# Two-layer network: gated linear recurrence, then banded attention with sinks

A Trainium2 kernel in raw Bass, and a series of changes to it. Each change is traced through the code, then its result is given.

Each layer projects normalised tokens through weights streamed by the sync engine into two raw slots. The scalar engine copies every projection operand into a high part, the vector or pool engine subtracts to get a low part, and the tensor engine adds three products per row into `proj_ps`. Layer A works head by head with level, state and output matmuls in `mix_ps`; layer B works pair by pair, each pair in four chunks of logits, softmax and values. The output projections run in 128-token tiles, some rows early while the last head or pair is finishing, and are then normalised and added to the residual. Nothing but program order on each engine and counting semaphores orders the engines, their PSUM banks and the reused slots.

## The inputs

The reference program's inputs, by name, type and shape:

~~~text
x: float32 [1, 1024, 1024]
norm_pre: float32 [2, 1024]
norm_post: float32 [2, 1024]
a_w_in: float32 [1, 1024, 4096]
a_lb_logits: float32 [1, 1024]
a_norm: float32 [1, 1024]
a_w_out: float32 [1, 1024, 1024]
b_w_in: float32 [1, 1024, 2304]
b_sinks: float32 [1, 16]
b_w_out: float32 [1, 1024, 1024]
~~~

## The kernel

This version passes the check below. Parts that the changes do not touch are left out, as marked.

~~~python
from collections import namedtuple
import numpy as np
import concourse.bass as bass
from concourse import mybir
F32 = mybir.dt.float32
F32R = mybir.dt.float32r
I32 = mybir.dt.int32
ALU = mybir.AluOpType
ACT = mybir.ActivationFunctionType
AX_X = mybir.AxisListType.X
P = 128
D = 1024
T = 1024
KB = D // P
X_SLOTS = 4
TB = T // P
HALF = 512
EPS = 1e-6
CHUNK = 64
NCH = T // CHUNK
NPAIR = NCH // 2
SUB = 16
HEADS = D // P
A_BLOCKS = 4
A_COLUMN = (D, 0, 3 * D, 2 * D)
DH = 64
KV = 2
NJ = 4
B_KV_BLOCKS = 2
GATE_COLUMN = D + 2 * KV * DH
MASKED = -1.0e30
FIRST_A = 0
FIRST_B = FIRST_A + A_BLOCKS * HEADS
EARLY = (HEADS - 1, 2 * (NJ - 1))
BLK_B = A_BLOCKS * HEADS
BLK_END = BLK_B + B_KV_BLOCKS + 4 * NJ
def build(nc, x, norm_pre, norm_post, a_w_in, a_lb_logits, a_norm, a_w_out, b_w_in, b_sinks,
# ... lines 38 to 46 left out
    KIB = 1024
# ... lines 48 to 128 left out
    ps = nc.alloc_psum_tensor("ps", [P, 8, HALF], F32)
# ... lines 130 to 156 left out
    S = namedtuple("Semaphores", names)(*(nc.alloc_semaphore(n) for n in names))
# ... lines 158 to 163 left out
    def low_part(layer, m):
        return (S.out_w_odd_lo if m % 2 else S.out_w_even_lo), 4 * layer + m // 2 + 1
# ... lines 166 to 172 left out
    def mixed_tile(t):
        return mixed[:, :, ds(t * P, P)]
# ... lines 175 to 185 left out
    with nc.Block() as block:
        @block.sync
        def _(sp):
            a_cols = a_w_in[0].rearrange("(k p) n -> p k n", p=P)
            b_cols = b_w_in[0].rearrange("(k p) n -> p k n", p=P)
            def load(slot, source, n):
                if not (isinstance(n, int) and n < 2):
                    sp.wait_ge(raw_loaded[slot], 16)
                    sp.wait_ge(S.lo_ready, n - 1)
                sp.dma_start(w_raw[:, slot], source).then_inc(raw_loaded[slot], 16)
            def a_head(h, first_block=0):
                for j in range(first_block, A_BLOCKS):
                    column = h * P + A_COLUMN[j]
                    if not first(h):
                        column = sp.snap(column)
                    load(j % 2, a_cols[:, :, ds(column, P)], h * A_BLOCKS + (FIRST_A + j))
            def out_weights(layer, w, w_raw_place):
                for m in range(KB):
                    half, k = m // 4, m % 4 * 2
                    if m == 0:
                        sp.wait_ge(S.last_half, (HEADS, HEADS + NJ)[layer])
                    elif half and k == 0:
                        sp.wait_ge(S.block_done, (BLK_B, BLK_END)[layer])
                    sp.dma_start(out_part(w_raw_place, m),
# ... lines 210 to 232 left out
        def _(pool):
# ... lines 234 to 238 left out
                pool.dma_start(gn_col[:], a_norm[0].rearrange("(h p) -> p h", p=P))\
                    .then_inc(S.const_loaded, 16)
                for blk in range(2):
                    pool.dma_start(sink[blk * DH:(blk + 1) * DH],
                                   b_sinks[0].rearrange("(j b e) -> b j e", j=NJ, b=2)[blk]
                                   .partition_broadcast(DH)).then_inc(S.const_loaded, 16)
            for t in range(X_SLOTS, TB):
                pool.wait_ge(S.in_scaled, t - X_SLOTS + 1)
                pool.dma_start(x_in[:, t % X_SLOTS], x[0, t * P:(t + 1) * P, :]).then_inc(x_in_loaded[t], 16)
            pool.memset(ones[:], 1.0 / P).then_inc(S.ones_set, 1)
            for t in (k1, k2, q1, scores):
                pool.memset(t[:], 0.0).then_inc(S.zeros_set, 1)
            def low_weights(layer, raw, w_hi, w_lo):
                for m in range(1, KB, 2):
                    pool.wait_ge(S.out_w_hi, KB * layer + m + 1)
                    pool.tensor_tensor(out_part(w_lo, m), out_part(raw, m), out_part(w_hi, m).bitcast(F32),
                                       ALU.subtract).then_inc(S.out_w_odd_lo, 1)
            low_weights(0, woA_raw, woA_hi, woA_lo)
            pool.wait_ge(S.mixed_ready, HEADS)
            pool.dma_start(gain_post[:], gain_row(norm_post, 0)).then_inc(S.gains_loaded, 16)
            pool.dma_start(gain_pre[:], gain_row(norm_pre, 1)).then_inc(S.gains_loaded, 16)
            def load_resid(source, layer, t, slot):
                pool.wait_ge(S.mix_lo_ready, t + (TB * layer + 1))
                pool.dma_start(mixed_tile(t), row_tile(source, t)).then_inc(resid_loaded[slot], 16)
            def store(target, layer, t, stored):
                pool.wait_ge(S.x1_ready, t + (TB * layer + 1))
                pool.dma_start(row_tile(target, t), mixed_tile(t)).then_inc(stored, 16)
            for slot in range(2):
                load_resid(x, 0, slot, slot)
            with pool.Fori(1, TB // 2) as i:
                for slot in range(2):
                    load_resid(x, 0, i * 2 + slot, slot)
                    store(x1_store, 0, i * 2 + (slot - 2), S.resid_stored)
            for t in range(TB - 2, TB):
                store(x1_store, 0, t, S.resid_stored)
            pool.wait_ge(S.out_tile_done, TB)
            pool.memset(q_even[:], 0.0).then_inc(S.zeroB_set, 1)
            pool.memset(q_odd[:], 0.0).then_inc(S.zeroB_set, 1)
# ... lines 277 to 321 left out
        def _(pe):
            def turn(src, dst):
                for k in range(KB):
                    last = pe.transpose(dst[:, k * P:(k + 1) * P], src[:, k * P:(k + 1) * P], ident[:])
                return last
            def three_pass(dst, w_hi, w_lo, v_hi, v_lo, start, stop):
                pe.matmul(dst, w_hi, v_hi, start=start, stop=False)
                pe.matmul(dst, w_lo, v_hi, start=False, stop=False)
                return pe.matmul(dst, w_hi, v_lo, start=False, stop=stop)
            def project(slot, half, h_hi, h_lo, rows=range(KB)):
                toks = slice(half * HALF, (half + 1) * HALF)
                for k in rows:
                    last = three_pass(proj_ps[slot][:, half, :], split_hi[:, slot, k, :], split_lo[:, slot, k, :],
                                      h_hi[:, k, toks], h_lo[:, k, toks], k == 0, k == KB - 1)
                return last
            pe.wait_ge(S.ident_loaded, 16)
            def turn_in(t):
                pe.wait_ge(S.in_scaled, t + 1)
                turn(x_scaled[:, t % 2], mix_flat[t % 2]).then_inc(S.in_turned, 1)
            for t in range(TB // 2 + 1):
                turn_in(t)
            for j in range(2):
                pe.wait_ge(S.lo_ready, j + 1)
                pe.wait_ge(S.in_lo_ready, TB // 2)
                project(j, 0, hA_hi, hA_lo)
                for t in ((TB // 2 + 1, TB // 2 + 2), (TB - 1,))[j]:
                    turn_in(t)
            pe.wait_ge(S.in_lo_ready, TB)
            for j in range(2):
                project(j, 1, hA_hi, hA_lo).then_inc(S.block_done, 1)
            pe.wait_ge(S.ones_set, 1)
            pe.wait_ge(S.zeros_set, 4)
            def turn_values(p):
                pe.wait_ge(S.val_ready, p + 1)
                turn(val, mix_flat[0]).then_inc(S.val_turned, 1)
            def turn_keys(p):
                pe.wait_ge(S.k_dec_ready, p + 1)
                turn(k_dec, mix_flat[1]).then_inc(S.k_dec_turned, 1)
# ... lines 360 to 364 left out
            def level3(p):
                pe.wait_ge(S.q3_ready, p + 1)
                pe.wait_ge(S.k3_ready, p + 1)
                pe.wait_ge(S.val_tok_ready, p + 1)
                level(k3, q3, mix_flat[0], S.level3_done)
            def updates(p):
                pe.wait_ge(S.val_tok_ready, p + 1)
                pe.wait_ge(S.k_dec_tok_ready, p + 1)
                for r in range(NPAIR - 1):
                    cols = slice(r * P, (r + 1) * P)
                    last = pe.matmul(mix_flat[1][:, cols], k_dec[:, cols], val[:, cols], start=True, stop=True)
                last.then_inc(S.update_done, 1)
            def level2(p):
                pe.wait_ge(S.k2_ready, p + 1)
                pe.wait_ge(S.level3_kept, p + 1)
                level(k2, q3, mix_flat[0], S.level2_done)
            def level1(p):
                pe.wait_ge(S.k1_ready, p + 1)
                pe.wait_ge(S.q1_ready, p + 1)
                pe.wait_ge(S.state_step, p * (NPAIR - 1) + (NPAIR - 1))
                level(k1, q1, mix_flat[1], S.level1_done)
            def level0(p):
                pe.wait_ge(S.k_dec_a_ready, p + 1)
                pe.wait_ge(S.q_dec_b_ready, p + 1)
                pe.wait_ge(S.level2_kept, p + 1)
                for r in range(NPAIR):
                    last = pe.matmul(mix_ps[0][0:CHUNK, 0, r * CHUNK:(r + 1) * CHUNK], k_dec_a[:, r, :],
                                     q_dec_b[:, r, :], start=True, stop=True)
                last.then_inc(S.level0_done, 1)
# ... lines 394 to 404 left out
            def means(p):
                pe.wait_ge(S.o_squared, p + 1)
                for half in range(2):
                    last = pe.matmul(mix_ps[0][:, half, :], ones[:], rstd[:, half * HALF:(half + 1) * HALF],
                                     start=True, stop=True)
                last.then_inc(S.mean_done, 1)
            def head_projections(h, between, first_block=0):
                free = ((S.gate_ready, 0), (S.val_ready, 0), (S.log_nf_ready, 1), (S.silu_q_ready, 1))
                for j in range(first_block, A_BLOCKS):
                    pe.wait_ge(S.lo_ready, h * A_BLOCKS + (j + 1))
                    sem, plus = free[j]
                    if plus or not first(h):
                        pe.wait_ge(sem, h + plus)
                    if j == 2:
                        pe.wait_ge(S.f_abs, h + 1)
                    for half in range(2):
                        last = project(j % 2, half, hA_hi, hA_lo)
                        if half == 1:
                            last.then_inc(S.block_done, 1)
# ... lines 424 to 432 left out
            last_head = HEADS - 1
            def early(t, half, *rows):
                early_rows(0, t, half, range(*rows))
            def out_rows(layer, slot, half, rows):
                w_hi, w_lo = ((woA_hi, woA_lo), (woB_hi, woB_lo))[layer]
                cols = slice(half * HALF, (half + 1) * HALF)
                for k in rows:
                    last = three_pass(proj_ps[slot][:, half, :], split_hi[:, slot, k, :], split_lo[:, slot, k, :],
                                      w_hi[:, k, cols], w_lo[:, k, cols], k == 0, k == KB - 1)
                return last
            def early_rows(layer, t, half, rows):
                if rows[0] == 0 and half == 0:
                    pe.wait_ge(S.early_lo_ready, 2 * layer + t + 1)
                    banks = (((S.gate_ready, HEADS),), ((S.val_ready, HEADS),),
# ... lines 447 to 450 left out
                for k in rows:
                    if t == 0 and k % 2 == 0:
                        pe.wait_ge(*low_part(layer, half * 4 + k // 2))
                    out_rows(layer, t, half, range(k, k + 1))
            def out_tile(layer, t, slot):
                pe.wait_ge(S.mix_lo_ready, t + (TB * layer + 1))
                pe.wait_ge(S.y_scaled, t + (TB * layer - 1))
                for half in range(2):
                    last = out_rows(layer, slot, half, range(KB))
                last.then_inc(S.out_tile_done, 1)
            def turn_h(t, slot):
                pe.wait_ge(S.h_scaled, t + 1)
                turn(y_norm[:, slot], mix_flat[slot]).then_inc(S.h_turned, 1)
            turn_values(last_head)
            turn_keys(last_head)
            early(0, 0, 0, 3)
            level3(last_head)
            updates(last_head)
            early(0, 0, 3, EARLY[0])
            level2(last_head)
            early(0, 1, 0, 3)
            level1(last_head)
            early(0, 1, 3, 6)
            level0(last_head)
            early(1, 0, 0, 3)
            outputs(last_head)
            early(0, 1, 6, EARLY[0])
            early(1, 0, 3, 5)
            means(last_head)
            early(1, 0, 5, EARLY[0])
            early(1, 1, 0, 4)
            pe.wait_ge(S.mix_lo_ready, 1)
            for half in range(2):
                last = out_rows(0, 0, half, range(EARLY[0], KB))
            last.then_inc(S.out_tile_done, 1)
            pe.wait_ge(S.mix_lo_ready, 2)
            out_rows(0, 1, 0, range(EARLY[0], KB))
            out_rows(0, 1, 1, range(4, KB)).then_inc(S.out_tile_done, 1)
            with pe.Fori(1, TB // 2) as i:
                for slot in range(2):
                    out_tile(0, i * 2 + slot, slot)
                    turn_h(i * 2 + (slot - 2), slot)
            turn_h(TB - 2, 0)
            pe.wait_ge(S.lo_ready, FIRST_B + 1)
            pe.wait_ge(S.y_scaled, TB - 1)
            pe.wait_ge(S.h_lo_ready, TB // 2)
            project(0, 0, hB_hi, hB_lo)
            pe.wait_ge(S.lo_ready, FIRST_B + 2)
            pe.wait_ge(S.y_scaled, TB)
            project(1, 0, hB_hi, hB_lo)
            turn_h(TB - 1, 1)
            pe.wait_ge(S.h_lo_ready, TB)
            for slot in range(2):
                project(slot, 1, hB_hi, hB_lo).then_inc(S.block_done, 1)
            def logits_of(p, c):
                if c == 0:
                    pe.wait_ge(S.q_even_ready, p * 2 + 2)
                    pe.wait_ge(S.q_odd_ready, p * 2 + 2)
                    pe.wait_ge(S.k_band_ready, p + 1)
                else:
                    pe.wait_ge(S.biased, p * 4 + c)
# ... lines 512 to 517 left out
                last.then_inc(S.logits_done, 1)
            def turn_probs(p, c):
                pe.wait_ge(S.probs_ready, p * 4 + (c + 1))
                if c:
                    pe.wait_ge(S.o_ready, p * 4 + c)
                src = logits[:, c % 2].rearrange("p n e k -> p (n e k)")
                turn(src, mix_flat[1]).then_inc(S.probs_turned, 1)
            def values_of(p, c):
                pe.wait_ge(S.probs_t_ready, p * 4 + (c + 1))
                if c == 0:
                    pe.wait_ge(S.v_band_ready, p + 1)
                for n in range(4):
                    for e in range(2):
                        last = pe.matmul(mix_ps[1][e * DH:(e + 1) * DH, 0, n * P:(n + 1) * P],
                                         v_band[:, 4 * c + n, :], probs_t[:, n, e, :], start=True, stop=True)
                last.then_inc(S.pv_done, 1)
# ... lines 534 to 536 left out
            def attn(*steps):
                return tuple((lambda p, f=f, c=c: f(p, c)) for f, c in steps)
            L, Tr, V = logits_of, turn_probs, values_of
            attention = ((), attn((L, 0)), (), attn((L, 1)), (), attn((Tr, 0), (L, 2)), attn((V, 0)), (),
                         attn((Tr, 1), (L, 3)), attn((V, 1)), (), attn((Tr, 2)), attn((V, 2)), (), attn((Tr, 3)),
                         attn((V, 3)))
            def step_projections(i, between):
                for j in range(4):
# ... lines 545 to 553 left out
                    for quarter in range(4):
                        rows = range(quarter % 2 * (KB // 2), (quarter % 2 + 1) * (KB // 2))
                        last = project(j % 2, quarter // 2, hB_hi, hB_lo, rows)
                        if quarter == 3:
                            last.then_inc(S.block_done, 1)
                        elif quarter == 1 and j == 3:
                            last.then_inc(S.last_half, 1)
                        for step in between[4 * j + quarter]:
# ... lines 562 to 567 left out
            logits_of(p, 1)
            early_rows(1, 0, 0, range(EARLY[1]))
            turn_probs(p, 0)
            logits_of(p, 2)
            early_rows(1, 0, 1, range(EARLY[1]))
            values_of(p, 0)
            turn_probs(p, 1)
            logits_of(p, 3)
            early_rows(1, 1, 0, range(EARLY[1]))
            values_of(p, 1)
            turn_probs(p, 2)
            pe.wait_ge(S.mix_lo_ready, TB + 1)
            for half in range(2):
                pe.wait_ge(*low_part(1, half * 4 + 3))
                last = out_rows(1, 0, half, range(EARLY[1], KB))
            last.then_inc(S.out_tile_done, 1)
            values_of(p, 2)
            pe.wait_ge(S.mix_lo_ready, TB + 2)
            out_rows(1, 1, 0, range(EARLY[1], KB))
            turn_probs(p, 3)
            out_rows(1, 1, 1, range(KB)).then_inc(S.out_tile_done, 1)
            values_of(p, 3)
            with pe.Fori(1, TB // 2) as i:
                out_tile(1, i * 2, 0)
                out_tile(1, i * 2 + 1, 1)
        @block.scalar
        def _(act):
            def exp_and_log():
                nc.scalar.preload_act_table_set("natural_log_exp_and_others")
            def inverse_rms(source, junk, col, squared, logged, ready, n, loaded):
# ... lines 598 to 607 left out
            def split_block(n, slot, free):
                act.wait_ge(raw_loaded[slot], (n - slot) * 8 + 16)
                if free is not None:
                    act.wait_ge(*free)
                nc.scalar.copy(split_hi[:, slot], w_raw[:, slot]).then_inc(S.hi_ready, 1)
            def split_out_weights(layer, m, raw, w_hi):
                act.wait_ge(out_w_loaded[m], 16 * layer + 16)
                nc.scalar.copy(out_part(w_hi, m), out_part(raw, m)).then_inc(S.out_w_hi, 1)
# ... lines 616 to 621 left out
            def high_in(t):
                act.wait_ge(S.in_turned, t + 1)
                nc.scalar.copy(hA_hi[:, :, ds(t * P, P)], mix_flat[t % 2].rearrange("p (k n) -> p k n", k=KB))\
                    .then_inc(S.in_hi_ready, 1)
            exp_and_log()
# ... lines 627 to 637 left out
            nc.scalar.activation(log1mlb_col[:], lb_col[:], ACT.Ln, scale=-1.0, bias=one_col[:])\
                .then_inc(S.bound_logged, 1)
            def value_buffer(p):
                act.wait_ge(S.block_done, p * A_BLOCKS + A_BLOCKS)
                nc.scalar.copy(val[:], flat(proj_ps[1])).then_inc(S.val_ready, 1)
            def values_by_token(p):
                act.wait_ge(S.val_turned, p + 1)
                nc.scalar.copy(val[:], mix_flat[0]).then_inc(S.val_tok_ready, 1)
            def keys_by_token(p):
                act.wait_ge(S.k_dec_turned, p + 1)
                nc.scalar.copy(k_dec[:], mix_flat[1]).then_inc(S.k_dec_tok_ready, 1)
# ... lines 649 to 695 left out
            def keep_level0(p):
                act.wait_ge(S.level1_kept, p + 1)
                act.wait_ge(S.level0_done, p + 1)
                nc.scalar.copy(scores[0:CHUNK, :, CHUNK:P],
                               mix_ps[0][0:CHUNK, 0, :].rearrange("p (r c) -> p r c", c=CHUNK))\
                    .then_inc(S.level0_kept, 1)
# ... lines 702 to 709 left out
            def head(h, previous, following):
                def next_block(j):
                    n = h * A_BLOCKS + j
                    split_block(n, j % 2, (S.block_done, n - 1) if not (first(h) and j < 2) else None)
                if previous:
                    next_block(1)
                    value_buffer(h - 1)
                    values_by_token(h - 1)
                    keys_by_token(h - 1)
# ... lines 719 to 739 left out
            last = HEADS - 1
            def weights_a(*ms):
                for m in ms:
                    split_out_weights(0, m, woA_raw, woA_hi)
            def split_early(layer, t, free):
                for sem, value in free:
                    act.wait_ge(sem, value)
                rows = slice(0, EARLY[layer])
                nc.scalar.copy(split_hi[:, t, rows], mixed_tile(t)[:, rows]).then_inc(S.early_hi_ready, 1)
            def split_late(layer, t, done):
                act.wait_ge(*done)
                rows = slice(EARLY[layer], KB)
                nc.scalar.copy(split_hi[:, t, rows], mixed_tile(t)[:, rows]).then_inc(S.mix_hi_ready, 1)
            weights_a(0, 1)
            split_early(0, 0, ((S.mixed_ready, HEADS - 1), (S.block_done, BLK_B - 1)))
            value_buffer(last)
            weights_a(2, 3)
            values_by_token(last)
            keys_by_token(last)
            weights_a(4)
            split_early(0, 1, ((S.block_done, BLK_B),))
            weights_a(5, 6)
            keep_level0(last)
            weights_a(7)
            square_output(last)
            inverse_head_rms(last)
            def split_mixed(layer, t, slot, free):
                for sem, value in free:
                    act.wait_ge(sem, value)
                nc.scalar.copy(split_hi[:, slot], mixed_tile(t)).then_inc(S.mix_hi_ready, 1)
            def norm_y(layer, t, slot, buffer):
                loaded = [(S.out_tile_done, t + (TB * layer + 1))]
                if not (isinstance(t, int) and t < 2):
                    loaded.append((S.h_turned, t - 1) if layer == 0 else (S.x1_ready, t + (TB - 1)))
                inverse_rms(flat(proj_ps[slot]), buffer[:, slot], slot, S.y_squared, S.y_logged, S.y_rms,
                            t + (TB * layer + 1), loaded)
            def high_h(t, slot):
                act.wait_ge(S.h_turned, t + 1)
                nc.scalar.copy(hB_hi[:, :, ds(t * P, P)], mix_flat[slot].rearrange("p (k n) -> p k n", k=KB))\
                    .then_inc(S.h_hi_ready, 1)
            def norm_x1(t, slot):
                inverse_rms(mixed_tile(t), y_norm[:, slot].rearrange("p (k n) -> p k n", k=KB), 2 + slot,
                            S.x1_squared, S.x1_logged, S.x1_rms, t + 1, [(S.x1_ready, t + 1)])
            split_late(0, 0, (S.mixed_ready, HEADS))
            split_late(0, 1, (S.mixed_ready, HEADS))
            norm_y(0, 0, 0, y_norm)
            split_mixed(0, 2, 0, ((S.out_tile_done, 1),))
            norm_x1(0, 0)
            norm_y(0, 1, 1, y_norm)
            norm_x1(1, 1)
            with act.Fori(1, TB // 2 - 1) as i:
                for slot in range(2):
                    t = i * 2 + slot
                    split_mixed(0, t + 1, 1 - slot, ((S.out_tile_done, t),))
                    norm_y(0, t, slot, y_norm)
                    high_h(t - 2, slot)
                    norm_x1(t, slot)
            split_mixed(0, TB - 1, 1, ((S.out_tile_done, TB - 2),))
            norm_y(0, TB - 2, 0, y_norm)
            high_h(TB - 4, 0)
            norm_x1(TB - 2, 0)
            split_block(FIRST_B, 0, (S.out_tile_done, TB - 1))
            norm_y(0, TB - 1, 1, y_norm)
            split_block(FIRST_B + 1, 1, (S.out_tile_done, TB))
            high_h(TB - 3, 1)
            norm_x1(TB - 1, 1)
# ... lines 806 to 813 left out
            def gate(i, blk):
                act.wait_ge(S.block_done, i * 4 + (BLK_B + 3 + blk))
                act.wait_ge(S.resid_stored, 16 * TB) if first(i) and blk == 0 else None
                nc.scalar.activation(mixed[:, ds(i * 2 + blk, 1), :].rearrange("p a n -> p (a n)"),
                                     flat(proj_ps[blk]), ACT.Silu).then_inc(S.gate_ready, 1)
            def even_queries(i, blk):
                act.wait_ge(S.zeroB_set, 4)
                act.wait_ge(S.block_done, i * 4 + (BLK_B + 5 + blk))
                if blk == 0 and not first(i):
                    act.wait_ge(S.logits_done, i * 4)
                nc.scalar.activation(q_even[0:DH, :, blk, :], by_chunk(proj_ps[blk])[0:DH], ACT.Copy, scale=DH ** -0.5)\
                    .then_inc(S.q_even_ready, 1)
            def exp_logits(p, c):
                act.wait_ge(S.sink_shifted, p * 4 + (c + 1))
                buf = c % 2
                nc.scalar.activation(sink_exp[:, buf], sink_exp[:, buf], ACT.Exp)
                for n in range(4):
                    for e in range(2):
                        row = n * 2 + e
                        last = nc.scalar.activation(logits[:, buf, n, e, :], logits[:, buf, n, e, :], ACT.Exp,
                                                    bias=neg_max[:, buf, row:row + 1],
                                                    accum_out=row_sum[:, buf, row:row + 1])
                last.then_inc(S.exped, 1)
            def probs_by_key(p, c):
                act.wait_ge(S.probs_turned, p * 4 + (c + 1))
                nc.scalar.copy(probs_t[:].rearrange("p n e k -> p (n e k)"), mix_flat[1])\
                    .then_inc(S.probs_t_ready, 1)
            X, C = exp_logits, probs_by_key
            def step(i, previous, following):
                attend = (lambda *steps: [f(i - 1, c) for f, c in steps]) if previous else (lambda *steps: None)
                if previous:
                    next_blk(i, 1)
                    even_queries(i - 1, 1)
                attend((X, 0))
                next_blk(i, 2)
                attend((X, 1))
                gate(i, 0)
                exp_and_log()
                attend((C, 0), (X, 2))
                next_blk(i, 3)
                gate(i, 1)
                exp_and_log()
                attend((C, 1), (X, 3), (C, 2))
                if following:
                    next_blk(i, 4)
                even_queries(i, 0)
                attend((C, 3))
            def values_by_token_b():
                act.wait_ge(S.v_turned, 1)
                nc.scalar.copy(v_tok[:].rearrange("p t d -> p (t d)"), mix_flat[1]).then_inc(S.v_tok_ready, 1)
            values_by_token_b()
            step(0, False, True)
            with act.Fori(1, NJ - 1) as i:
                step(i, True, True)
            step(NJ - 1, True, False)
            last = NJ - 1
            def weights_b(*ms):
                for m in ms:
                    split_out_weights(1, m, woB_raw, woB_hi)
            weights_b(0, 1)
            split_early(1, 0, ((S.o_ready, 4 * (NJ - 1)), (S.block_done, BLK_END - 1)))
            even_queries(last, 1)
            weights_b(2, 3)
            exp_logits(last, 0)
            exp_logits(last, 1)
            probs_by_key(last, 0)
            weights_b(4, 5, 6)
            split_early(1, 1, ((S.block_done, BLK_END),))
            exp_logits(last, 2)
            probs_by_key(last, 1)
            split_late(1, 0, (S.o_ready, 4 * NJ - 3))
            split_late(1, 1, (S.o_ready, 4 * NJ - 3))
            weights_b(7)
            exp_logits(last, 3)
            probs_by_key(last, 2)
            norm_y(1, 0, 0, y_last)
            split_mixed(1, 2, 0, ((S.out_tile_done, TB + 1), (S.o_ready, 4 * NJ - 2)))
            probs_by_key(last, 3)
            norm_y(1, 1, 1, y_last)
            split_mixed(1, 3, 1, ((S.out_tile_done, TB + 2),))
            norm_y(1, 2, 0, y_last)
            act.wait_ge(S.o_ready, 4 * NJ)
            with act.Fori(2, TB // 2) as i:
                split_mixed(1, i * 2, 0, ((S.out_tile_done, i * 2 + (TB - 1)),))
                norm_y(1, i * 2 - 1, 1, y_last)
                split_mixed(1, i * 2 + 1, 1, ((S.out_tile_done, i * 2 + TB),))
                norm_y(1, i * 2, 0, y_last)
            norm_y(1, TB - 1, 1, y_last)
        @block.vector
        def _(dve):
            v = nc.vector
            def split_block(n, slot):
                dve.wait_ge(S.hi_ready, n + 1)
                v.tensor_tensor(split_lo[:, slot], w_raw[:, slot], split_hi[:, slot].bitcast(F32), ALU.subtract)\
                    .then_inc(S.lo_ready, 1)
            def split_out_weights(layer, m, raw, w_hi, w_lo):
                dve.wait_ge(S.out_w_hi, KB * layer + m + 1)
                v.tensor_tensor(out_part(w_lo, m), out_part(raw, m), out_part(w_hi, m).bitcast(F32), ALU.subtract)\
                    .then_inc(S.out_w_even_lo, 1)
# ... lines 913 to 923 left out
            def low_in(t):
                dve.wait_ge(S.in_hi_ready, t + 1)
                cols = slice(t * P, (t + 1) * P)
                v.tensor_tensor(hA_lo[:, :, cols], mix_flat[t % 2].rearrange("p (k n) -> p k n", k=KB),
                                hA_hi[:, :, cols].bitcast(F32), ALU.subtract).then_inc(S.in_lo_ready, 1)
            for t in range(TB):
                scale_in(t)
# ... lines 931 to 947 left out
            def keep(n, bank, done, kept, p):
                dve.wait_ge(S.zeros_set, 4)
                if n == 2:
                    dve.wait_ge(S.level2_kept, p + 1)
                dve.wait_ge(done, p + 1)
                mask = masks[:, n:n + 1, :].broadcast_to([P, NPAIR, P])
                v.copy_predicated(scores[:], mask, mix_flat[bank].rearrange("p (r c) -> p r c", c=P))\
                    .then_inc(kept, 1)
            def states(p):
                dve.wait_ge(S.update_done, p + 1)
                for r in range(NPAIR - 1):
                    update = mix_flat[1][:, r * P:(r + 1) * P]
                    if r == 0:
                        v.tensor_copy(state[:, 0, :], update).then_inc(S.state_step, 1)
                    else:
                        dve.wait_ge(S.state_step, p * (NPAIR - 1) + r)
                        v.scalar_tensor_tensor(state[:, r, :], state[:, r - 1, :], pair_decay[:, r:r + 1], update,
                                               ALU.mult, ALU.add).then_inc(S.state_step, 1)
# ... lines 966 to 983 left out
            HC = CHUNK // 2
# ... lines 985 to 1080 left out
            def split_early(layer, t):
                dve.wait_ge(S.early_hi_ready, 2 * layer + t + 1)
                rows = slice(0, EARLY[layer])
                v.tensor_tensor(split_lo[:, t, rows], mixed_tile(t)[:, rows], split_hi[:, t, rows].bitcast(F32),
                                ALU.subtract).then_inc(S.early_lo_ready, 1)
            def split_late(layer, t):
                dve.wait_ge(S.mix_hi_ready, TB * layer + t + 1)
                rows = slice(EARLY[layer], KB)
                v.tensor_tensor(split_lo[:, t, rows], mixed_tile(t)[:, rows], split_hi[:, t, rows].bitcast(F32),
                                ALU.subtract).then_inc(S.mix_lo_ready, 1)
            def weights_a(m):
                split_out_weights(0, m, woA_raw, woA_hi, woA_lo)
            weights_a(0)
            split_early(0, 0)
            weights_a(2)
            keep(0, 0, S.level3_done, S.level3_kept, last)
            states(last)
            keep(1, 0, S.level2_done, S.level2_kept, last)
            weights_a(4)
            weights_a(6)
            keep(2, 1, S.level1_done, S.level1_kept, last)
            split_early(0, 1)
            norm_and_gate(last)
            def split_mixed(layer, t, slot):
                dve.wait_ge(S.mix_hi_ready, t + (TB * layer + 1))
                v.tensor_tensor(split_lo[:, slot], mixed_tile(t), split_hi[:, slot].bitcast(F32), ALU.subtract)\
                    .then_inc(S.mix_lo_ready, 1)
            def add_y(layer, t, slot, buffer, gain):
                n = t + (TB * layer + 1)
                dve.wait_ge(S.y_rms, n)
                v.scalar_tensor_tensor(buffer[:, slot], flat(proj_ps[slot]), rms[:, slot:slot + 1], gain[:],
                                       ALU.mult, ALU.mult).then_inc(S.y_scaled, 1)
                dve.wait_ge(S.y_scaled, n)
                dve.wait_ge(resid_loaded[slot], (t - slot) * 8 + (64 * layer + 16))
                v.tensor_tensor(mixed_tile(t), buffer[:, slot].rearrange("p (k n) -> p k n", k=KB), mixed_tile(t),
                                ALU.add).then_inc(S.x1_ready, 1)
            def low_h(t, slot):
                dve.wait_ge(S.h_hi_ready, t + 1)
                cols = ds(t * P, P)
                v.tensor_tensor(hB_lo[:, :, cols], mix_flat[slot].rearrange("p (k n) -> p k n", k=KB),
                                hB_hi[:, :, cols].bitcast(F32), ALU.subtract).then_inc(S.h_lo_ready, 1)
            def scale_h(t, slot):
                dve.wait_ge(S.x1_rms, t + 1)
                v.scalar_tensor_tensor(y_norm[:, slot].rearrange("p (k n) -> p k n", k=KB), mixed_tile(t),
                                       rms[:, 2 + slot:3 + slot], gain_pre[:].rearrange("p (k n) -> p k n", k=KB),
                                       ALU.mult, ALU.mult).then_inc(S.h_scaled, 1)
            split_late(0, 0)
            split_late(0, 1)
            dve.wait_ge(S.gains_loaded, 32)
            add_y(0, 0, 0, y_norm, gain_post)
            split_mixed(0, 2, 0)
            scale_h(0, 0)
            add_y(0, 1, 1, y_norm, gain_post)
            scale_h(1, 1)
            with dve.Fori(1, TB // 2 - 1) as i:
                for slot in range(2):
                    t = i * 2 + slot
                    split_mixed(0, t + 1, 1 - slot)
                    add_y(0, t, slot, y_norm, gain_post)
                    low_h(t - 2, slot)
                    scale_h(t, slot)
            split_mixed(0, TB - 1, 1)
            add_y(0, TB - 2, 0, y_norm, gain_post)
            low_h(TB - 4, 0)
# ... lines 1145 to 1155 left out
            dve.wait_ge(S.sinks_negated, 1)
            def odd_queries(i, blk):
                dve.wait_ge(S.zeroB_set, 4)
                dve.wait_ge(S.block_done, i * 4 + (BLK_B + 5 + blk))
                if blk == 0 and not first(i):
                    dve.wait_ge(S.logits_done, i * 4)
                v.tensor_scalar(q_odd[DH:P, :, blk, :], by_chunk(proj_ps[blk])[DH:P], DH ** -0.5, None, ALU.mult)\
                    .then_inc(S.q_odd_ready, 1)
            def shift(p, c):
                n, buf = p * 4 + (c + 1), c % 2
                dve.wait_ge(S.logits_done, n)
                lg = logits[:, buf].rearrange("p (r n) e k -> p r (n e k)", r=2)
                table = bias[:, ds(p, 1), :].broadcast_to([P, 2, 4 * P])
                v.tensor_tensor(lg, mix_flat[0].rearrange("p (r m) -> p r m", r=2), table, ALU.add)\
                    .then_inc(S.biased, 1)
                dve.wait_ge(S.biased, n)
                if c == 0:
                    v.memset(logits[:, buf, 0, :, CHUNK:P], MASKED).then_inc(S.edge_masked, 1)
                    dve.wait_ge(S.edge_masked, p + 1)
                by_row = logits[:, buf].rearrange("p n e k -> p (n e) k")
                v.tensor_reduce(neg_max[:, buf], by_row, AX_X, ALU.max).then_inc(S.max_part, 1)
                dve.wait_ge(S.max_part, n)
                rows = neg_max[:, buf].rearrange("p (n e) -> p n e", e=2)
                neg_sinks = sink[:, ds(p, 1), :].broadcast_to([P, 4, 2])
                v.scalar_tensor_tensor(rows, rows, -1.0, neg_sinks, ALU.mult, ALU.min).then_inc(S.max_ready, 1)
                dve.wait_ge(S.max_ready, n)
                v.tensor_tensor(sink_exp[:, buf].rearrange("p (n e) -> p n e", e=2), rows, neg_sinks, ALU.subtract)\
                    .then_inc(S.sink_shifted, 1)
            def normalise(p, c):
                n, buf = p * 4 + (c + 1), c % 2
                by_row = logits[:, buf].rearrange("p n e k -> p (n e) k")
                dve.wait_ge(S.exped, n)
                v.tensor_tensor(row_sum[:, buf], row_sum[:, buf], sink_exp[:, buf], ALU.add).then_inc(S.sum_ready, 1)
                dve.wait_ge(S.sum_ready, n)
                v.reciprocal(row_sum[:, buf], row_sum[:, buf]).then_inc(S.inverse_ready, 1)
                dve.wait_ge(S.inverse_ready, n)
                v.tensor_tensor(by_row, by_row, row_sum[:, buf].unsqueeze(2).broadcast_to([P, 8, P]), ALU.mult)\
                    .then_inc(S.probs_ready, 1)
            def gate_output(p, c):
                dve.wait_ge(S.pv_done, p * 4 + (c + 1))
                dve.wait_ge(S.gate_ready, p * 2 + (HEADS + 2))
                for blk in range(2):
                    dst = mixed[:, ds(p * 2 + blk, 1), 4 * CHUNK * c:4 * CHUNK * (c + 1)]\
                        .rearrange("p a (n q) -> p (a n) q", q=CHUNK)
                    src = mix_ps[1][:, 0, :].rearrange("p (n b q) -> p n b q", b=2, q=CHUNK)[:, :, blk, :]
                    last = v.tensor_tensor(dst, src, dst, ALU.mult)
                last.then_inc(S.o_ready, 1)
            M, N, G = shift, normalise, gate_output
            def step(i, previous, following):
                attend = (lambda *steps: [f(i - 1, c) for f, c in steps]) if previous else (lambda *steps: None)
                n = i * 4 + (FIRST_B + 2)
                if previous:
                    split_block(n + 1, 1)
                    odd_queries(i - 1, 1)
                attend((M, 0), (M, 1))
                split_block(n + 2, 0)
                attend((N, 0), (M, 2), (N, 1), (G, 0))
                split_block(n + 3, 1)
                attend((M, 3), (G, 1), (N, 2), (N, 3), (G, 2))
                if following:
                    split_block(n + 4, 0)
                odd_queries(i, 0)
                attend((G, 3))
            step(0, False, True)
            with dve.Fori(1, NJ - 1) as i:
                step(i, True, True)
            step(NJ - 1, True, False)
            last = NJ - 1
            def weights_b(m):
                split_out_weights(1, m, woB_raw, woB_hi, woB_lo)
            weights_b(0)
            split_early(1, 0)
            odd_queries(last, 1)
            weights_b(2)
            shift(last, 0)
            shift(last, 1)
            normalise(last, 0)
            weights_b(4)
            weights_b(6)
            split_early(1, 1)
            shift(last, 2)
            normalise(last, 1)
            gate_output(last, 0)
            split_late(1, 0)
            split_late(1, 1)
            gate_output(last, 1)
            shift(last, 3)
            normalise(last, 2)
            normalise(last, 3)
            gate_output(last, 2)
            dve.wait_ge(S.gain_last_loaded, 16)
            add_y(1, 0, 0, y_last, gain_last)
            split_mixed(1, 2, 0)
            gate_output(last, 3)
            add_y(1, 1, 1, y_last, gain_last)
            split_mixed(1, 3, 1)
            add_y(1, 2, 0, y_last, gain_last)
            with dve.Fori(2, TB // 2) as i:
                split_mixed(1, i * 2, 0)
                add_y(1, i * 2 - 1, 1, y_last, gain_last)
                split_mixed(1, i * 2 + 1, 1)
                add_y(1, i * 2, 0, y_last, gain_last)
            add_y(1, TB - 1, 1, y_last, gain_last)
# ... lines 1259 to 1281 left out
def kernel(**inputs):
# ... lines 1283 to 1289 left out
    handles = [nc.dram_tensor(f"in_{n}", a.shape, mybir.dt.from_np(a.dtype), kind="ExternalInput").ap()
               for n, a in arrays.items()]
    out = nc.dram_tensor("out", (1, T, D), F32, kind="ExternalOutput").ap()
    x1_store = nc.dram_tensor("x1_store", (1, T, D), F32).ap()
# ... lines 1294 to 1297 left out
~~~

## The check

Each version is built for the chip and then run in the instruction-level simulator with its race detector on. The run must end, and the outputs must be finite and agree with the reference within bounds. A version can fail by a data race (a PSUM bank conflict among them), a semaphore race, a deadlock, NaN or inf, wrong values, a read of memory that it has not written, or a refusal by the build. The simulator fills memory that was never written with NaN and refuses most reads of bytes that still belong to an earlier tile.

## Change 1, to the kernel above

~~~diff
--- before.py
+++ after.py
@@ -581,11 +581,13 @@
                 pe.wait_ge(*low_part(1, half * 4 + 3))
                 last = out_rows(1, 0, half, range(EARLY[1], KB))
             last.then_inc(S.out_tile_done, 1)
-            values_of(p, 2)
+            turn_probs(p, 2)
             pe.wait_ge(S.mix_lo_ready, TB + 2)
             out_rows(1, 1, 0, range(EARLY[1], KB))
+            values_of(p, 2)
+            out_rows(1, 1, 1, range(KB // 2))
             turn_probs(p, 3)
-            out_rows(1, 1, 1, range(KB)).then_inc(S.out_tile_done, 1)
+            out_rows(1, 1, 1, range(KB // 2, KB)).then_inc(S.out_tile_done, 1)
             values_of(p, 3)
             with pe.Fori(1, TB // 2) as i:
                 out_tile(1, i * 2, 0)
@@ -750,13 +752,13 @@
                 act.wait_ge(*done)
                 rows = slice(EARLY[layer], KB)
                 nc.scalar.copy(split_hi[:, t, rows], mixed_tile(t)[:, rows]).then_inc(S.mix_hi_ready, 1)
-            weights_a(0, 1)
+            weights_a(0)
+            value_buffer(last)
+            weights_a(1)
             split_early(0, 0, ((S.mixed_ready, HEADS - 1), (S.block_done, BLK_B - 1)))
-            value_buffer(last)
-            weights_a(2, 3)
             values_by_token(last)
             keys_by_token(last)
-            weights_a(4)
+            weights_a(2, 3, 4)
             split_early(0, 1, ((S.block_done, BLK_B),))
             weights_a(5, 6)
             keep_level0(last)
~~~

On the tensor engine turn_probs(p, 2) and values_of(p, 2) calls are rearranged around a split final out_rows, and on the scalar engine value_buffer(last) moves ahead of most weights_a calls. Two things are to be checked: whether mix_flat[1] is rewritten, and probs_turned raised, once per chunk after probs_by_key's previous copy, and whether value_buffer(last) can finish before split_early(0, 0) is issued.

`turn` fills the 1024 columns of `mix_flat[1]`, two PSUM banks, and `turn_probs` raises `S.probs_turned` by one; for the last pair, p = 3, the chunks own counts 13 to 16. After the diff `turn_probs(p, 2)` stands behind `values_of(p, 1)` and again where `values_of(p, 2)` stood. The first call brings the count to 15, which releases the scalar copy in `probs_by_key(last, 2)`. The second waits for `S.probs_ready` 15 and `S.o_ready` 14, both already met. Between the calls the tensor engine awaits `S.mix_lo_ready` and `low_part`, fed by `split_late` and `weights_b`, which precede that copy in scalar order. No wait between the calls names `S.probs_t_ready` 15, so transposes can write banks still being read, a collision on the Trainium skill's page "PSUM — Partial Sum Buffer".

The extra call also lifts the count to 16 early for `probs_by_key(last, 3)`, but that copy comes later.

`value_buffer(last)` waits for `S.block_done` 7 * 4 + 4 = 32. `head_projections` raises it behind `lo_ready`, `free` and `f_abs`, none raised by `split_early(0, 0)`. That move holds; the bank conflict remains.

Verdict: it fails with a data race.

Result: the version failed with a data race.

~~~text
PsumBankConflict: PSUM bank conflict (core 0): Activation READ(ps) and the earlier PE WRITE(ps) both use PSUM bank 6, partitions 0-31, and nothing orders them: the earlier instruction is PE instruction #3926 and engine Activation is only synchronized with PE instructions through #3910. Two engines may not access one 2048-byte PSUM bank within the same 32-partition quadrant at the same time, reads included and whether or not their bytes overlap (here partitions 0-127 on PE and 0-127 on Activation): the bank is one single-ported RAM per partition and the hardware does not arbitrate. On trn2 the NEFF runs to completion and NRT reports TRAINIUM_NC_ERROR_TYPE_PSUM_COLLISION (NRT_EXEC_COMPLETED_WITH_ERR, code 1004), a colliding read can return corrupted data and a colliding Activation or DVE write is mostly dropped; measured for every pairing of a PE write, an Activation read or write and a DVE read or write in one block, clean across quadrants and across banks. Order the two with a semaphore wait, or put them on different banks. (neuron-cc's scheduler fences such pairs, in a pass concourse does not run; Tile serializes the accesses to each PSUM bank.)
[cut]
~~~

## Change 2, to the kernel above

~~~diff
--- before.py
+++ after.py
@@ -245,7 +245,7 @@
             for t in range(X_SLOTS, TB):
                 pool.wait_ge(S.in_scaled, t - X_SLOTS + 1)
                 pool.dma_start(x_in[:, t % X_SLOTS], x[0, t * P:(t + 1) * P, :]).then_inc(x_in_loaded[t], 16)
-            pool.memset(ones[:], 1.0 / P).then_inc(S.ones_set, 1)
+            pool.memset(ones[:].bitcast(F32), 1.0 / P).then_inc(S.ones_set, 1)
             for t in (k1, k2, q1, scores):
                 pool.memset(t[:], 0.0).then_inc(S.zeros_set, 1)
             def low_weights(layer, raw, w_hi, w_lo):
@@ -259,6 +259,8 @@
             pool.dma_start(gain_pre[:], gain_row(norm_pre, 1)).then_inc(S.gains_loaded, 16)
             def load_resid(source, layer, t, slot):
                 pool.wait_ge(S.mix_lo_ready, t + (TB * layer + 1))
+                if not (isinstance(t, int) and t + layer < 2):
+                    pool.wait_ge(resid_loaded[slot], (t - slot) * 8 + 64 * layer)
                 pool.dma_start(mixed_tile(t), row_tile(source, t)).then_inc(resid_loaded[slot], 16)
             def store(target, layer, t, stored):
                 pool.wait_ge(S.x1_ready, t + (TB * layer + 1))
@@ -343,9 +345,11 @@
             for j in range(2):
                 pe.wait_ge(S.lo_ready, j + 1)
                 pe.wait_ge(S.in_lo_ready, TB // 2)
-                project(j, 0, hA_hi, hA_lo)
-                for t in ((TB // 2 + 1, TB // 2 + 2), (TB - 1,))[j]:
-                    turn_in(t)
+                project(j, 0, hA_hi, hA_lo, range(KB // 2))
+                turn_in(TB // 2 + 1 + 2 * j)
+                project(j, 0, hA_hi, hA_lo, range(KB // 2, KB))
+                if j == 0:
+                    turn_in(TB // 2 + 2)
             pe.wait_ge(S.in_lo_ready, TB)
             for j in range(2):
                 project(j, 1, hA_hi, hA_lo).then_inc(S.block_done, 1)
~~~

The ones buffer is filled through an F32 view, load_resid gains a wait on resid_loaded, and the first-half projections are split around turn_in calls. Two things are to be checked: whether the value load_resid awaits on resid_loaded[slot] is what that slot's earlier loads raise, and whether the F32 memset of ones is accepted for the matmuls in means.

The first two `load_resid` calls have integer t = 0 and 1 in layer 0, so `t + layer < 2` skips the wait. In the loop t = 2i + slot, so `(t - slot) * 8` is 16i: 16, 32, 48. Before pass i the slot has had i loads, each `.then_inc(resid_loaded[slot], 16)`. For layer 1 the added 64 is layer 0's 4 × 16, and `add_y` awaits exactly 16 more for the same tile. The wait therefore asks only for loads already issued.

`1.0 / P` is 2^-7, whose mantissa is empty, so the F32 pattern needs no rounding in any 4-byte float view. The bitcast covers the same bytes, and `means` still passes `ones[:]`, behind `pe.wait_ge(S.ones_set, 1)`.

The split projections cover rows 0 to 3 and 4 to 7 once each, with start at `k == 0` and stop at `k == KB - 1`. Tiles 5, 6 and 7 are each turned once, into `mix_flat`, while the sum stays in `proj_ps[j]`. First-half `project` calls raise no semaphore, and the rows moved behind a `turn_in` still come before the `project(j, 1, ...)` calls that raise `S.block_done`. Each `turn_in` keeps its wait on `S.in_scaled`, the wait under which tiles 2 to 4 already reuse `mix_flat`.

Verdict: it passes the check.

Result: the version passed the check.

## Change 3, on top of change 2

~~~diff
--- before.py
+++ after.py
@@ -245,7 +245,7 @@
             for t in range(X_SLOTS, TB):
                 pool.wait_ge(S.in_scaled, t - X_SLOTS + 1)
                 pool.dma_start(x_in[:, t % X_SLOTS], x[0, t * P:(t + 1) * P, :]).then_inc(x_in_loaded[t], 16)
-            pool.memset(ones[:].bitcast(F32), 1.0 / P).then_inc(S.ones_set, 1)
+            pool.memset(ones[:], 1.0 / P).then_inc(S.ones_set, 1)
             for t in (k1, k2, q1, scores):
                 pool.memset(t[:], 0.0).then_inc(S.zeros_set, 1)
             def low_weights(layer, raw, w_hi, w_lo):
@@ -467,22 +467,21 @@
                 turn(y_norm[:, slot], mix_flat[slot]).then_inc(S.h_turned, 1)
             turn_values(last_head)
             turn_keys(last_head)
-            early(0, 0, 0, 3)
+            early(0, 0, 0, 2)
             level3(last_head)
             updates(last_head)
-            early(0, 0, 3, EARLY[0])
+            early(0, 0, 2, EARLY[0])
             level2(last_head)
-            early(0, 1, 0, 3)
             level1(last_head)
-            early(0, 1, 3, 6)
+            early(0, 1, 0, 4)
             level0(last_head)
-            early(1, 0, 0, 3)
+            early(0, 1, 4, 6)
             outputs(last_head)
             early(0, 1, 6, EARLY[0])
-            early(1, 0, 3, 5)
+            early(1, 0, 0, 1)
             means(last_head)
-            early(1, 0, 5, EARLY[0])
-            early(1, 1, 0, 4)
+            early(1, 0, 1, EARLY[0])
+            early(1, 1, 0, 2)
             pe.wait_ge(S.mix_lo_ready, 1)
             for half in range(2):
                 last = out_rows(0, 0, half, range(EARLY[0], KB))
@@ -579,17 +578,18 @@
             logits_of(p, 3)
             early_rows(1, 1, 0, range(EARLY[1]))
             values_of(p, 1)
-            turn_probs(p, 2)
             pe.wait_ge(S.mix_lo_ready, TB + 1)
             for half in range(2):
                 pe.wait_ge(*low_part(1, half * 4 + 3))
                 last = out_rows(1, 0, half, range(EARLY[1], KB))
             last.then_inc(S.out_tile_done, 1)
-            values_of(p, 2)
+            turn_probs(p, 2)
             pe.wait_ge(S.mix_lo_ready, TB + 2)
             out_rows(1, 1, 0, range(EARLY[1], KB))
+            values_of(p, 2)
+            out_rows(1, 1, 1, range(KB // 2))
             turn_probs(p, 3)
-            out_rows(1, 1, 1, range(KB)).then_inc(S.out_tile_done, 1)
+            out_rows(1, 1, 1, range(KB // 2, KB)).then_inc(S.out_tile_done, 1)
             values_of(p, 3)
             with pe.Fori(1, TB // 2) as i:
                 out_tile(1, i * 2, 0)
@@ -754,13 +754,13 @@
                 act.wait_ge(*done)
                 rows = slice(EARLY[layer], KB)
                 nc.scalar.copy(split_hi[:, t, rows], mixed_tile(t)[:, rows]).then_inc(S.mix_hi_ready, 1)
-            weights_a(0, 1)
+            weights_a(0)
+            value_buffer(last)
+            weights_a(1)
             split_early(0, 0, ((S.mixed_ready, HEADS - 1), (S.block_done, BLK_B - 1)))
-            value_buffer(last)
-            weights_a(2, 3)
             values_by_token(last)
             keys_by_token(last)
-            weights_a(4)
+            weights_a(2, 3, 4)
             split_early(0, 1, ((S.block_done, BLK_B),))
             weights_a(5, 6)
             keep_level0(last)
@@ -786,8 +786,8 @@
                             S.x1_squared, S.x1_logged, S.x1_rms, t + 1, [(S.x1_ready, t + 1)])
             split_late(0, 0, (S.mixed_ready, HEADS))
             split_late(0, 1, (S.mixed_ready, HEADS))
+            split_mixed(0, 2, 0, ((S.out_tile_done, 1),))
             norm_y(0, 0, 0, y_norm)
-            split_mixed(0, 2, 0, ((S.out_tile_done, 1),))
             norm_x1(0, 0)
             norm_y(0, 1, 1, y_norm)
             norm_x1(1, 1)
@@ -875,18 +875,19 @@
                 for m in ms:
                     split_out_weights(1, m, woB_raw, woB_hi)
             weights_b(0, 1)
+            even_queries(last, 1)
             split_early(1, 0, ((S.o_ready, 4 * (NJ - 1)), (S.block_done, BLK_END - 1)))
-            even_queries(last, 1)
-            weights_b(2, 3)
+            weights_b(2, 3, 4)
             exp_logits(last, 0)
+            weights_b(5)
             exp_logits(last, 1)
             probs_by_key(last, 0)
-            weights_b(4, 5, 6)
+            weights_b(6)
             split_early(1, 1, ((S.block_done, BLK_END),))
             exp_logits(last, 2)
-            probs_by_key(last, 1)
             split_late(1, 0, (S.o_ready, 4 * NJ - 3))
             split_late(1, 1, (S.o_ready, 4 * NJ - 3))
+            probs_by_key(last, 1)
             weights_b(7)
             exp_logits(last, 3)
             probs_by_key(last, 2)
@@ -1099,8 +1100,8 @@
             weights_a(2)
             keep(0, 0, S.level3_done, S.level3_kept, last)
             states(last)
+            weights_a(4)
             keep(1, 0, S.level2_done, S.level2_kept, last)
-            weights_a(4)
             weights_a(6)
             keep(2, 1, S.level1_done, S.level1_kept, last)
             split_early(0, 1)
@@ -1131,8 +1132,8 @@
             split_late(0, 0)
             split_late(0, 1)
             dve.wait_ge(S.gains_loaded, 32)
+            split_mixed(0, 2, 0)
             add_y(0, 0, 0, y_norm, gain_post)
-            split_mixed(0, 2, 0)
             scale_h(0, 0)
             add_y(0, 1, 1, y_norm, gain_post)
             scale_h(1, 1)
@@ -1211,9 +1212,9 @@
                 if previous:
                     split_block(n + 1, 1)
                     odd_queries(i - 1, 1)
-                attend((M, 0), (M, 1))
+                attend((M, 0), (M, 1), (N, 0))
                 split_block(n + 2, 0)
-                attend((N, 0), (M, 2), (N, 1), (G, 0))
+                attend((M, 2), (N, 1), (G, 0))
                 split_block(n + 3, 1)
                 attend((M, 3), (G, 1), (N, 2), (N, 3), (G, 2))
                 if following:
@@ -1227,24 +1228,24 @@
             last = NJ - 1
             def weights_b(m):
                 split_out_weights(1, m, woB_raw, woB_hi, woB_lo)
+            odd_queries(last, 1)
             weights_b(0)
             split_early(1, 0)
-            odd_queries(last, 1)
             weights_b(2)
             shift(last, 0)
+            weights_b(4)
             shift(last, 1)
             normalise(last, 0)
-            weights_b(4)
             weights_b(6)
             split_early(1, 1)
+            normalise(last, 1)
             shift(last, 2)
-            normalise(last, 1)
             gate_output(last, 0)
             split_late(1, 0)
             split_late(1, 1)
+            normalise(last, 2)
+            shift(last, 3)
             gate_output(last, 1)
-            shift(last, 3)
-            normalise(last, 2)
             normalise(last, 3)
             gate_output(last, 2)
             dve.wait_ge(S.gain_last_loaded, 16)
~~~

The plain ones memset returns, the early output rows are redistributed, and calls are reordered on the tensor, scalar and vector engines. Two things are to be checked: whether split_mixed(0, 2, 0) rewrites slot 0 of split_hi and split_lo only after tile 0's matmuls, and whether every row k is accumulated exactly once into proj_ps[1][:, 1, :] for output tile 1.

Tile 0's last reads of slot 0 are `out_rows(0, 0, half, range(EARLY[0], KB))`, row 7 of both halves, and the final matmul raises `S.out_tile_done` to 1. The Trainium skill's page "TensorE: Matmul & The Clock Gate" says matmuls complete in program order, so all earlier reads are over by then. The scalar `split_mixed(0, 2, 0, ((S.out_tile_done, 1),))` waits for that and raises `S.mix_hi_ready` to 3, which the vector `split_mixed(0, 2, 0)` awaits. Slot 0 is safe.

Output tile 1, half 1, needs rows 0 to 7. `early(1, 1, 0, 4)` has become `early(1, 1, 0, 2)`, which adds rows 0 and 1. The closing line is untouched: `out_rows(0, 1, 1, range(4, KB))` adds rows 4 to 7 and stops at `k == KB - 1`. No other layer 0 call names that tile and half; the other calls complete half 0 and tile 0. Rows 2 and 3 are never added.

`S.out_tile_done` still rises to 2, since no wait counts rows. `norm_y` and `add_y` carry a finite sum of six rows out of eight for columns 512 to 1023 of tokens 128 to 255.

Verdict: it gives wrong values.

Result: the version gave wrong values.

~~~text
output 0 (1, 1024, 1024): relative error 1.192e-01 (under 2e-2 is asked for); farthest at (0, 186, 813): -1.1208562850952148 for -4.366547584533691
~~~

## Change 4, on top of change 2

~~~diff
--- before.py
+++ after.py
@@ -245,7 +245,7 @@
             for t in range(X_SLOTS, TB):
                 pool.wait_ge(S.in_scaled, t - X_SLOTS + 1)
                 pool.dma_start(x_in[:, t % X_SLOTS], x[0, t * P:(t + 1) * P, :]).then_inc(x_in_loaded[t], 16)
-            pool.memset(ones[:].bitcast(F32), 1.0 / P).then_inc(S.ones_set, 1)
+            pool.memset(ones[:], 1.0 / P).then_inc(S.ones_set, 1)
             for t in (k1, k2, q1, scores):
                 pool.memset(t[:], 0.0).then_inc(S.zeros_set, 1)
             def low_weights(layer, raw, w_hi, w_lo):
@@ -467,29 +467,28 @@
                 turn(y_norm[:, slot], mix_flat[slot]).then_inc(S.h_turned, 1)
             turn_values(last_head)
             turn_keys(last_head)
-            early(0, 0, 0, 3)
+            early(0, 0, 0, 2)
             level3(last_head)
             updates(last_head)
-            early(0, 0, 3, EARLY[0])
+            early(0, 0, 2, EARLY[0])
             level2(last_head)
-            early(0, 1, 0, 3)
             level1(last_head)
-            early(0, 1, 3, 6)
+            early(0, 1, 0, 4)
             level0(last_head)
-            early(1, 0, 0, 3)
+            early(0, 1, 4, 6)
             outputs(last_head)
             early(0, 1, 6, EARLY[0])
-            early(1, 0, 3, 5)
+            early(1, 0, 0, 1)
             means(last_head)
-            early(1, 0, 5, EARLY[0])
-            early(1, 1, 0, 4)
+            early(1, 0, 1, EARLY[0])
+            early(1, 1, 0, 2)
             pe.wait_ge(S.mix_lo_ready, 1)
             for half in range(2):
                 last = out_rows(0, 0, half, range(EARLY[0], KB))
             last.then_inc(S.out_tile_done, 1)
             pe.wait_ge(S.mix_lo_ready, 2)
             out_rows(0, 1, 0, range(EARLY[0], KB))
-            out_rows(0, 1, 1, range(4, KB)).then_inc(S.out_tile_done, 1)
+            out_rows(0, 1, 1, range(2, KB)).then_inc(S.out_tile_done, 1)
             with pe.Fori(1, TB // 2) as i:
                 for slot in range(2):
                     out_tile(0, i * 2 + slot, slot)
@@ -501,8 +500,9 @@
             project(0, 0, hB_hi, hB_lo)
             pe.wait_ge(S.lo_ready, FIRST_B + 2)
             pe.wait_ge(S.y_scaled, TB)
-            project(1, 0, hB_hi, hB_lo)
+            project(1, 0, hB_hi, hB_lo, range(KB // 2))
             turn_h(TB - 1, 1)
+            project(1, 0, hB_hi, hB_lo, range(KB // 2, KB))
             pe.wait_ge(S.h_lo_ready, TB)
             for slot in range(2):
                 project(slot, 1, hB_hi, hB_lo).then_inc(S.block_done, 1)
@@ -579,17 +579,18 @@
             logits_of(p, 3)
             early_rows(1, 1, 0, range(EARLY[1]))
             values_of(p, 1)
-            turn_probs(p, 2)
             pe.wait_ge(S.mix_lo_ready, TB + 1)
             for half in range(2):
                 pe.wait_ge(*low_part(1, half * 4 + 3))
                 last = out_rows(1, 0, half, range(EARLY[1], KB))
             last.then_inc(S.out_tile_done, 1)
-            values_of(p, 2)
+            turn_probs(p, 2)
             pe.wait_ge(S.mix_lo_ready, TB + 2)
             out_rows(1, 1, 0, range(EARLY[1], KB))
+            values_of(p, 2)
+            out_rows(1, 1, 1, range(KB // 2))
             turn_probs(p, 3)
-            out_rows(1, 1, 1, range(KB)).then_inc(S.out_tile_done, 1)
+            out_rows(1, 1, 1, range(KB // 2, KB)).then_inc(S.out_tile_done, 1)
             values_of(p, 3)
             with pe.Fori(1, TB // 2) as i:
                 out_tile(1, i * 2, 0)
@@ -754,13 +755,13 @@
                 act.wait_ge(*done)
                 rows = slice(EARLY[layer], KB)
                 nc.scalar.copy(split_hi[:, t, rows], mixed_tile(t)[:, rows]).then_inc(S.mix_hi_ready, 1)
-            weights_a(0, 1)
+            weights_a(0)
+            value_buffer(last)
+            weights_a(1)
             split_early(0, 0, ((S.mixed_ready, HEADS - 1), (S.block_done, BLK_B - 1)))
-            value_buffer(last)
-            weights_a(2, 3)
             values_by_token(last)
             keys_by_token(last)
-            weights_a(4)
+            weights_a(2, 3, 4)
             split_early(0, 1, ((S.block_done, BLK_B),))
             weights_a(5, 6)
             keep_level0(last)
@@ -786,8 +787,8 @@
                             S.x1_squared, S.x1_logged, S.x1_rms, t + 1, [(S.x1_ready, t + 1)])
             split_late(0, 0, (S.mixed_ready, HEADS))
             split_late(0, 1, (S.mixed_ready, HEADS))
+            split_mixed(0, 2, 0, ((S.out_tile_done, 1),))
             norm_y(0, 0, 0, y_norm)
-            split_mixed(0, 2, 0, ((S.out_tile_done, 1),))
             norm_x1(0, 0)
             norm_y(0, 1, 1, y_norm)
             norm_x1(1, 1)
@@ -875,18 +876,19 @@
                 for m in ms:
                     split_out_weights(1, m, woB_raw, woB_hi)
             weights_b(0, 1)
+            even_queries(last, 1)
             split_early(1, 0, ((S.o_ready, 4 * (NJ - 1)), (S.block_done, BLK_END - 1)))
-            even_queries(last, 1)
-            weights_b(2, 3)
+            weights_b(2, 3, 4)
             exp_logits(last, 0)
+            weights_b(5)
             exp_logits(last, 1)
             probs_by_key(last, 0)
-            weights_b(4, 5, 6)
+            weights_b(6)
             split_early(1, 1, ((S.block_done, BLK_END),))
             exp_logits(last, 2)
-            probs_by_key(last, 1)
             split_late(1, 0, (S.o_ready, 4 * NJ - 3))
             split_late(1, 1, (S.o_ready, 4 * NJ - 3))
+            probs_by_key(last, 1)
             weights_b(7)
             exp_logits(last, 3)
             probs_by_key(last, 2)
@@ -1099,8 +1101,8 @@
             weights_a(2)
             keep(0, 0, S.level3_done, S.level3_kept, last)
             states(last)
+            weights_a(4)
             keep(1, 0, S.level2_done, S.level2_kept, last)
-            weights_a(4)
             weights_a(6)
             keep(2, 1, S.level1_done, S.level1_kept, last)
             split_early(0, 1)
@@ -1227,24 +1229,24 @@
             last = NJ - 1
             def weights_b(m):
                 split_out_weights(1, m, woB_raw, woB_hi, woB_lo)
+            odd_queries(last, 1)
             weights_b(0)
             split_early(1, 0)
-            odd_queries(last, 1)
             weights_b(2)
             shift(last, 0)
+            weights_b(4)
             shift(last, 1)
             normalise(last, 0)
-            weights_b(4)
             weights_b(6)
             split_early(1, 1)
+            normalise(last, 1)
             shift(last, 2)
-            normalise(last, 1)
             gate_output(last, 0)
             split_late(1, 0)
             split_late(1, 1)
+            normalise(last, 2)
+            shift(last, 3)
             gate_output(last, 1)
-            shift(last, 3)
-            normalise(last, 2)
             normalise(last, 3)
             gate_output(last, 2)
             dve.wait_ge(S.gain_last_loaded, 16)
~~~

Early output rows are redistributed, project(1, 0, ...) is split around turn_h(TB - 1, 1), and calls are reordered on three engines. Two things are to be checked: whether early(1, 1, 0, 2) and range(2, KB) cover each row of that half exactly once, and whether the reordered shift, normalise and gate_output waits form no cycle with turn_probs, values_of and split_late.

`early(1, 1, 0, 2)` adds rows 0 and 1, starting at `k == 0`; `out_rows(0, 1, 1, range(2, KB))` adds rows 2 to 7 and stops at `k == KB - 1`. That is eight rows, once each. Their weight parts m = 4 to 7 were awaited through `low_part` by tile 0's `early(0, 1, ...)` calls, and row 7 waits for `S.mix_lo_ready` 2. The split `project(1, 0, ...)` takes rows 0 to 3 and 4 to 7 once each and raises no semaphore, and `turn_h` keeps its wait on `S.h_scaled`.

For p = 3, `shift(last, 0)` and `shift(last, 1)` need `S.logits_done` 13 and 14. `normalise(last, 0)` needs `exp_logits(last, 0)`, fed by the first shift. `turn_probs(p, 0)` follows, releasing `logits_of(p, 2)` (15) and `probs_by_key(last, 0)`, behind which stand scalar `weights_b(6)` and `split_early(1, 1)`. So `normalise(last, 1)` and `shift(last, 2)` proceed.

`values_of(p, 0)` lets `gate_output(last, 0)` raise `S.o_ready` to 13, opening both `split_late` calls and `turn_probs(p, 1)`. `logits_of(p, 3)`, `probs_by_key(last, 1)` and `values_of(p, 1)` follow. `normalise(last, 2)`, `shift(last, 3)` and `gate_output(last, 1)` then supply `turn_probs(p, 2)` with `S.probs_ready` 15 and `S.o_ready` 14. `values_of(p, 2)` and `gate_output(last, 2)` open `turn_probs(p, 3)`. Each wait names an earlier link, so no circle closes.

Verdict: it passes the check.

Result: the version passed the check.

## Change 5, on top of change 4

~~~diff
--- before.py
+++ after.py
@@ -1133,8 +1133,8 @@
             split_late(0, 0)
             split_late(0, 1)
             dve.wait_ge(S.gains_loaded, 32)
+            split_mixed(0, 2, 0)
             add_y(0, 0, 0, y_norm, gain_post)
-            split_mixed(0, 2, 0)
             scale_h(0, 0)
             add_y(0, 1, 1, y_norm, gain_post)
             scale_h(1, 1)
@@ -1213,9 +1213,9 @@
                 if previous:
                     split_block(n + 1, 1)
                     odd_queries(i - 1, 1)
-                attend((M, 0), (M, 1))
+                attend((M, 0), (M, 1), (N, 0))
                 split_block(n + 2, 0)
-                attend((N, 0), (M, 2), (N, 1), (G, 0))
+                attend((M, 2), (N, 1), (G, 0))
                 split_block(n + 3, 1)
                 attend((M, 3), (G, 1), (N, 2), (N, 3), (G, 2))
                 if following:
~~~

On the vector engine split_mixed(0, 2, 0) moves ahead of add_y(0, 0, ...), and in step normalise of chunk 0 moves ahead of split_block(n + 2, 0). Two things are to be checked: whether split_lo[:, 0] is rewritten only after tile 0's matmuls have read it, and whether the exped value that normalise awaits can be reached without that later split_block.

In the version it starts from, the scalar `split_mixed(0, 2, 0, ((S.out_tile_done, 1),))` already precedes `norm_y(0, 0, 0, y_norm)`. `S.out_tile_done` reaches 1 on tile 0's last matmul, and the Trainium skill's page "TensorE: Matmul & The Clock Gate" states that matmuls complete in program order. The scalar copy raises `S.mix_hi_ready` to 3, after two from `split_late`. The vector `split_mixed(0, 2, 0)` waits for `t + (TB * layer + 1)` = 3, so slot 0 has been read. `add_y(0, 0, 0, y_norm, gain_post)` writes `mixed_tile(0)`, not tile 2, and raises nothing on that path.

In `step`, `normalise` of chunk 0 waits for `S.exped`. On the scalar engine `attend((X, 0))` stands ahead of `next_blk(i, 2)` and needs `S.sink_shifted` from the first shift. On the tensor engine `attention` puts L of chunks 0 and 1 in entries 1 and 3, inside projection j = 0. With n = i * 4 + (FIRST_B + 2), block n + 2 is that step's j = 2. Both shifts and the exponential therefore run without it, and `split_block` writes `split_lo[:, 0]`, which `normalise` never touches.

Verdict: it passes the check.

Result: the version passed the check.
